# A change to a kernel

A Trainium2 kernel in Tile for eight cores. Each change is traced through the code before it is run; then its result is given, and at the end why.

## The inputs

From the reference program:

~~~python
D_MODEL = 1024
BATCH = 1
SEQ = 1024
DEPTH = 1
CHUNK = 64
HEAD_DIM = 64
RWKV_WIDTH = D_MODEL // 2
RWKV_HEADS = RWKV_WIDTH // HEAD_DIM
SC_WIDTH = D_MODEL // 4
SC_KERNEL = 3
CF_WIDTH = D_MODEL // 4
CF_KERNEL = 31
MIX_WIDTH = RWKV_WIDTH + SC_WIDTH + CF_WIDTH
IN_WIDTH = 3 * RWKV_WIDTH + 3 * SC_WIDTH + 2 * CF_WIDTH
DECAY_RANK = 64
ICLR_RANK = 64
GATE_RANK = 128
FFN_HIDDEN = ((8 * D_MODEL + 3 * 256 - 1) // (3 * 256)) * 256
NORM_EPS = 1e-6
LN_EPS = 1e-5
GN_EPS = 64e-5
kernel_name = "hymba_rwkv7_shortconv_conformer_trunk"
_drawn_inputs = setup_float32
def setup_float32(seed: int = 0) -> dict:
    key = jax.random.key(0)
    ks = iter(jax.random.split(key, 40))
    nrm = lambda shape, s: jax.random.normal(next(ks), shape, jnp.float32) * s
    unif = lambda shape: jax.random.uniform(next(ks), shape, jnp.float32)
    L = DEPTH
    return {
        "x": nrm((BATCH, SEQ, D_MODEL), 1.0),
        "w_in": nrm((L, D_MODEL, IN_WIDTH), D_MODEL ** -0.5),
        "mu_rkv": unif((L, 3 * RWKV_WIDTH)),
        "mu_wag": unif((L, 3, D_MODEL)),
        "w0": nrm((L, RWKV_WIDTH), 0.5),
        "w1": nrm((L, D_MODEL, DECAY_RANK), D_MODEL ** -0.5),
        "w2": nrm((L, DECAY_RANK, RWKV_WIDTH), 0.5 * DECAY_RANK ** -0.5),
        "a0": nrm((L, RWKV_WIDTH), 0.5),
        "a1": nrm((L, D_MODEL, ICLR_RANK), D_MODEL ** -0.5),
        "a2": nrm((L, ICLR_RANK, RWKV_WIDTH), 0.5 * ICLR_RANK ** -0.5),
        "g1": nrm((L, D_MODEL, GATE_RANK), D_MODEL ** -0.5),
        "g2": nrm((L, GATE_RANK, RWKV_WIDTH), GATE_RANK ** -0.5),
        "k_k": 0.85 + nrm((L, RWKV_WIDTH), 0.05),
        "k_a": 1.0 + nrm((L, RWKV_WIDTH), 0.05),
        "r_k": nrm((L, RWKV_HEADS, HEAD_DIM), 0.1),
        "lnx_g": 1.0 + nrm((L, RWKV_WIDTH), 0.05),
        "lnx_b": nrm((L, RWKV_WIDTH), 0.01),
        "sc_conv_w": nrm((L, SC_KERNEL, SC_WIDTH), SC_KERNEL ** -0.5),
        "cf_conv_w": nrm((L, CF_KERNEL, CF_WIDTH), CF_KERNEL ** -0.5),
        "cf_conv_b": nrm((L, CF_WIDTH), 0.01),
        "cf_ln_g": 1.0 + nrm((L, CF_WIDTH), 0.05),
        "cf_ln_b": nrm((L, CF_WIDTH), 0.01),
        "w_o": nrm((L, MIX_WIDTH, D_MODEL), MIX_WIDTH ** -0.5),
        "w_gate": nrm((L, D_MODEL, FFN_HIDDEN), D_MODEL ** -0.5),
        "w_up": nrm((L, D_MODEL, FFN_HIDDEN), D_MODEL ** -0.5),
        "w_down": nrm((L, FFN_HIDDEN, D_MODEL), FFN_HIDDEN ** -0.5),
        "pre_mix_g": 1.0 + nrm((L, D_MODEL), 0.05),
        "post_mix_g": 1.0 + nrm((L, D_MODEL), 0.05),
        "pre_ffn_g": 1.0 + nrm((L, D_MODEL), 0.05),
        "post_ffn_g": 1.0 + nrm((L, D_MODEL), 0.05),
    }
def setup_float32(seed=0):
    import zlib
    import numpy as np
    out = dict(_drawn_inputs(seed))
    spreads = {}
    factors = {'k_k': 64.0,
     'lnx_b': 21.553,
     'cf_conv_b': 7.924,
     'cf_ln_g': 2.705,
     'cf_ln_b': 22.234,
     'w1': 3.142,
     'w2': 3.128,
     'k_a': 3.255,
     'lnx_g': 4.107}
    for name, (base, spread) in spreads.items():
        noise = np.random.default_rng([zlib.crc32(name.encode()), seed]).standard_normal(out[name].shape)
        drawn = base * np.exp(spread * noise) if base else spread * noise
        out[name] = __import__('jax').numpy.asarray(drawn.astype(out[name].dtype))
    for name, factor in factors.items():
        out[name] = (out[name] * factor).astype(out[name].dtype)
    return out
def setup_inputs():
    return {k: jnp.asarray(v).astype(jnp.bfloat16) for k, v in setup_float32(0).items()}
~~~

## The kernel

This version passes the check below. Parts that the changes do not touch are left out, as marked.

~~~python
import numpy as np
import ml_dtypes
from concourse import mybir
from concourse.libnrt import PhysicalAddress, get_dma_mask_from_physical
from concourse.libnrt_rust import logical_to_physical_core_id
import concourse.bass as bass
AF = mybir.ActivationFunctionType
ALU = mybir.AluOpType
BF = mybir.dt.bfloat16
F32 = mybir.dt.float32
AX = mybir.AxisListType
G8 = [list(range(8))]
C8 = ("core_a", "core_b", "hbm")
def input_shard_spec():
    return {
        "w0": (None, C8),
        "a0": (None, C8),
        "k_k": (None, C8),
        "k_a": (None, C8),
        "lnx_g": (None, C8),
        "lnx_b": (None, C8),
        "r_k": (None, C8, None),
# ... lines 23 to 48 left out
    for bs in (16, 32, 64):
# ... lines 50 to 59 left out
def kernel(tc, ins, outs):
    nc = tc.nc
    V, S, PE, PL, SP = nc.vector, nc.scalar, nc.tensor, nc.gpsimd, nc.sync
# ... lines 63 to 69 left out
    pers = tc.alloc_tile_pool(name="pers", bufs=1)
    rw = tc.alloc_tile_pool(name="rw", bufs=1)
    early = tc.alloc_tile_pool(name="early", bufs=1, side="right")
    conv = tc.alloc_tile_pool(name="conv", bufs=1, side="right")
    ps = tc.alloc_tile_pool(name="ps", bufs=6, space=bass.MemoryType.PSUM)
    ps2 = tc.alloc_tile_pool(name="ps2", bufs=2, space=bass.MemoryType.PSUM)
    def T(pool, shape, dt, name, **k):
        return pool.tile(shape, dt, name=name, **k)
    def bank(name):
        return ps.tile([128, 512], F32, name=name, tag="b")
    def bank2(name):
        return ps2.tile([128, 512], F32, name=name, tag="cp")
    def bank2b(name):
        return ps2.tile([128, 1024], BF, name=name, tag="cp")
    def bankb(name):
        return ps.tile([128, 1024], BF, name=name, tag="b")
    ct = T(pers, [128, tab.shape[1]], BF, "ct")
    def cst(n):
        a, b = off[n]
        return ct[:, a:b]
# ... lines 90 to 114 left out
    w0z = T(pers, [128, 64], BF, "w0z")
    wg2 = T(pers, [128, 64], BF, "wg2")
    V.memset(wz2[:], 0.0)
    V.memset(wa2[:], 0.0)
    V.memset(w0z[:], 0.0)
    wrkv = T(early, [128, 8, 192], BF, "wrkv")
    for i in (1, 2, 0):
        SP.dma_start(out=wrkv[:, :, i * 64:(i + 1) * 64],
                     in_=w_in[:, bass.ds(pid * 64 + 512 * i, 64)].rearrange("(p a) n -> p a n", a=8))
    SP.dma_start(out=r2[0:3, 0:64], in_=ins["mu_rkv"][0].rearrange("(q c) -> q c", q=3)[:, bass.ds(pid * 64, 64)])
    SP.dma_start(out=wz2[0:64, :], in_=ins["w2"][0])
    SP.dma_start(out=wa2[64:128, :], in_=ins["a2"][0])
    SP.dma_start(out=w0z[0:1, :], in_=ins["w0"][0].unsqueeze(0))
# ... lines 128 to 132 left out
    def load_r1():
        return [
            PL.dma_start(out=r1[32:40, :], in_=ins["pre_ffn_g"][0].rearrange("(a p) -> a p", p=128)),
            PL.dma_start(out=r1[40:46, :], in_=ins["sc_conv_w"][0].rearrange("k (a p) -> (k a) p", p=128)),
            PL.dma_start(out=r1[46:108, :], in_=ins["cf_conv_w"][0].rearrange("k (a p) -> (k a) p", p=128)),
            PL.dma_start(out=r1[108:110, :], in_=ins["cf_conv_b"][0].rearrange("(a p) -> a p", p=128)),
            PL.dma_start(out=r1[110:112, :], in_=ins["cf_ln_g"][0].rearrange("(a p) -> a p", p=128)),
            PL.dma_start(out=r1[112:114, :], in_=ins["cf_ln_b"][0].rearrange("(a p) -> a p", p=128)),
        ]
# ... lines 142 to 145 left out
    def load_wo():
        l_ = [SP.dma_start(out=wo[:, b, :],
                           in_=ins["w_o"][0][0:512, :].rearrange("(R b p) n -> b R p n", b=4, p=16)[b]) for b in range(4)]
        l_ += [SP.dma_start(out=wo[:, 4 + 2 * b:6 + 2 * b, :],
                            in_=ins["w_o"][0][512 + 256 * b:768 + 256 * b, :].rearrange("(a p) n -> p a n", p=128))
               for b in range(2)]
        l_.append(SP.dma_start(out=gpo[:], in_=ins["post_mix_g"][0].partition_broadcast(128)))
        l_.append(SP.dma_start(out=gpf[:], in_=ins["post_ffn_g"][0].partition_broadcast(128)))
        return l_
    def load_wsc(i):
        return SP.dma_start(out=wsc[:, :, i * 256:(i + 1) * 256],
                            in_=w_in[:, 1536 + i * 256:1536 + (i + 1) * 256].rearrange("(p a) n -> p a n", a=8))
    OG = [(1, 2, 0, 512), (1, 2, 512, 1024), (4, 6, 0, 512), (2, 4, 0, 256), (6, 8, 0, 256), (4, 6, 512, 1024),
          (2, 4, 256, 640), (6, 8, 256, 640), (2, 4, 640, 1024), (6, 8, 640, 1024)]
    HB = [(i * 512, min(2816, (i + 1) * 512)) for i in range(6)]
    def const1(v, name):
        t_ = T(pers, [128, 1], F32, name)
        V.memset(t_[:], v)
        return t_[:]
# ... lines 165 to 170 left out
    def sigmoid(dst, src, shape, name, bias=0.0, pool=rw, scale=-1.0):
        e_ = T(pool, shape, F32, name + "_e")
        S.activation(out=e_[:], in_=src, func=AF.Exp, scale=scale, bias=bias)
        S.activation(out=e_[:], in_=e_[:], func=AF.Ln, bias=1.0)
        S.activation(out=dst, in_=e_[:], func=AF.Exp, scale=-1.0)
# ... lines 176 to 194 left out
    rkv = [T(rw, [128, 4, 128], BF, n) for n in ("r_eo", "k_eo", "v_eo")]
# ... lines 196 to 201 left out
    ET = mybir.EngineType
    def after(d_, name):
        tc.add_manual_dep(d_.ins, name, mybir.DependencyInfo(mybir.DependencyClass.Sync, mybir.DependencyReason.DATA))
# ... lines 205 to 214 left out
    def heat(n):
        for _ in range(n):
            PE.matmul(wb[:], lhsT=zt[:, 0:128], rhs=zt[:], start=True, stop=True)
    heat(10)
    S.activation(out=junk[:, 0:512], in_=xo[:, 0:512], func=AF.Square, accum_out=sso[:, 0:1])
    V.scalar_tensor_tensor(out=jv[:], in0=xo[:, 512:1024], scalar=1.0, in1=xo[:, 512:1024], op0=ALU.mult, op1=ALU.mult,
                           accum_out=ssd[:, 0:1])
    V.tensor_tensor(out=sso[:, 0:1], in0=sso[:, 0:1], in1=ssd[:, 0:1], op=ALU.add)
    V.tensor_copy(out=gf[:], in_=gT)
    V.tensor_copy(out=muf[:], in_=pTb[:, 0:24])
# ... lines 225 to 227 left out
    V.scalar_tensor_tensor(out=gl[:], in0=xl[:], scalar=1.0, in1=xl[:], op0=ALU.mult, op1=ALU.mult, accum_out=sl_[:])
    V.tensor_copy(out=sl2[:], in_=sl_[:])
# ... lines 230 to 234 left out
    V.tensor_scalar(out=dgo[:], in0=idn, scalar1=rso[:, 0:1], scalar2=None, op0=ALU.mult)
# ... lines 236 to 238 left out
    V.scalar_tensor_tensor(out=gl[:], in0=xl[:], scalar=flag[:], in1=gT, op0=ALU.mult, op1=ALU.mult)
    V.tensor_scalar(out=hs[:, :, 1:2], in0=gl[:].unsqueeze(2), scalar1=rl[:], scalar2=None, op0=ALU.mult)
    for n, (a0_, a1_) in enumerate(((0, 2), (4, 6), (6, 8))):
        V.tensor_tensor(out=hs[:, a0_:a1_, 2:130],
                        in0=hb[a0_ // 4][:, (a0_ % 4) * 128:(a0_ % 4 + 2) * 128].rearrange("p (a t) -> p a t", a=2),
                        in1=gT[:, a0_:a1_].unsqueeze(2).to_broadcast([128, 2, 128]), op=ALU.mult)
# ... lines 245 to 248 left out
    def send(c):
        inc = cc.remote_dma_broadcast_einops(hg[c][:].rearrange("p r a t -> p r (a t)"),
                                             hs[:, 2 * c:2 * c + 2, :].rearrange("p a t -> p (a t)"),
                                             remote_sem=cc.sems[c], repeat="R p c -> S p R c")
        cc.wait_inc(cc.sems[c], inc, acquire=[hg[c][:]])
# ... lines 254 to 256 left out
    for d_ in load_r1():
        tc.add_manual_dep(d_.ins, trig_h, mybir.DependencyInfo(mybir.DependencyClass.NoSync, mybir.DependencyReason.DATA))
    pjb = {}
    def proj_mm(q, h, c):
        if c == 0:
            pjb[q, h] = bank("pj%d%d" % (q, h))
        b_ = pjb[q, h]
        for a_ in range(2):
            a = 2 * c + a_
            for p in range(2):
                rhs = hg[c][:].rearrange("p (h i q) a t -> p h q i a t", h=2, q=2)[:, h, p, :, a_, 1:130]
                PE.matmul(b_[p * 64:(p + 1) * 64, 0:258].rearrange("p (c t) -> p c t", t=129),
                          lhsT=wrkv[:, a, q * 64:(q + 1) * 64], rhs=rhs, start=(a == 0), stop=(a == 7))
    def proj_ev(q, h):
        pm = rw.tile([128, 2, 129], BF, name="pm", tag="pm", bufs=2)
        src = pjb[q, h][:, 0:258].rearrange("p (c t) -> p c t", t=129)
        if q == 0:
            S.activation(out=pm[:], in_=src, func=AF.Copy, scale=mu_q[q])
        else:
            V.tensor_scalar(out=pm[:], in0=src, scalar1=mu_q[q], scalar2=None, op0=ALU.mult)
        V.scalar_tensor_tensor(out=rkv[q][:, 2 * h:2 * h + 2, :], in0=src[:, :, 1:129], scalar=omu[q],
                               in1=pm[:, :, 0:128], op0=ALU.mult, op1=ALU.add)
    r_, k_, v_ = [t_[:].rearrange("p i t -> p (i t)") for t_ in rkv]
    def EO(name, dt=BF):
        t_ = T(rw, [128, 512], dt, name)
        return t_
    def eo3(t_):
        return t_.rearrange("p (i t) -> p i t", i=4)
    def lora2(rhs_j, w_, name, mk):
        b2 = mk(name)
        for p in range(2):
            PE.matmul(b2[p * 64:(p + 1) * 64, :].rearrange("p (i t) -> p i t", i=4), lhsT=w_[:],
                      rhs=lall[:, :, rhs_j, :].rearrange("p (i q) t -> p q i t", q=2)[:, p], start=True, stop=True)
        return b2
    def to_tok(src3, name):
        b2 = bankb("tt" + name)
        for i in range(4):
            PE.transpose(b2[:, i * 128:(i + 1) * 128], src3[:, i, :], idn)
        return b2
    def diag(eng, j):
        return eng.tensor_scalar(out=dg[:, j, :], in0=idn, scalar1=pT[:, 40 + j:41 + j], scalar2=1.0, op0=ALU.mult, op1=ALU.mult)
# ... lines 298 to 303 left out
    cu = T(rw, [128, 2, 128], BF, "cu")
    xq = T(rw, [128, 2, 128], BF, "xq")
    rc = T(rw, [128, 128], F32, "rc")
    cst_ = {}
    def v3c(b2, n):
        return b2[:, 0:2 * n].rearrange("p (c t) -> p c t", c=2)
    def proj(i, cbs=(0, 1)):
        if 0 in cbs:
            cst_[i] = bank2("sc%d" % i)
        b2 = cst_[i]
        for cb_ in cbs:
            for a in range(8):
                PE.matmul(b2[:, cb_ * 160:(cb_ + 1) * 160], lhsT=wsc[:, a, i * 256 + cb_ * 128:i * 256 + cb_ * 128 + 128],
                          rhs=hTo[:, a, :], start=(a == 0), stop=(a == 7))
        return v3c(b2, 160)
    def conv_a():
        S.activation(out=sgc_e[:], in_=sgc_e[:], func=AF.Ln, bias=1.0)
        S.activation(out=sgc_e[:], in_=sgc_e[:], func=AF.Exp, scale=-1.0)
    def conv_b():
        V.tensor_tensor(out=uc[:], in0=v3c(cst_[3], 160), in1=sgc_e[:], op=ALU.mult)
    def conv_c():
        S.copy(out=us[:], in_=proj(2))
    def conv_e():
        V.tensor_tensor(out=us[:], in0=v3c(cst_[1], 160), in1=us[:], op=ALU.mult)
    def conv_g():
        S.copy(out=gbs[:], in_=v3c(cst_[0], 160)[:, :, 32:160])
    def conv_h():
        b2 = bank2("cvs")
        for cb_ in range(2):
            for k in range(3):
                PE.matmul(b2[:, cb_ * 128:(cb_ + 1) * 128], lhsT=dg[:, k * 2 + cb_, :], rhs=us[:, cb_, 30 + k:158 + k],
                          start=(k == 0), stop=(k == 2))
        V.tensor_tensor(out=scT[:], in0=v3c(b2, 128), in1=gbs[:], op=ALU.mult)
    cvl = [(cb_, k) for cb_ in range(2) for k in range(31)]
    def conv_i(n):
        if "cvc" not in cst_:
            cst_["cvc"] = bank2("cvc")
        for _ in range(n):
            if not cvl:
                return
            cb_, k = cvl.pop(0)
            PE.matmul(cst_["cvc"][:, cb_ * 128:(cb_ + 1) * 128], lhsT=dg[:, 6 + k * 2 + cb_, :], rhs=uc[:, cb_, 2 + k:130 + k],
                      start=(k == 0), stop=(k == 30))
    def conv_j():
        for cb_ in range(2):
            S.activation(out=cu[:, cb_, :], in_=cst_["cvc"][:, cb_ * 128:(cb_ + 1) * 128], func=AF.Identity,
                         bias=pT[:, 108 + cb_:109 + cb_])
    def conv_mean(src, name):
        b2 = bank(name)
        for cb_ in range(2):
            PE.matmul(b2[:, 0:128], lhsT=cst("mean"), rhs=src[:, cb_, :], start=(cb_ == 0), stop=(cb_ == 1))
        return b2
    def conv_k(b2):
        V.tensor_tensor(out=xc[:], in0=cu[:], in1=b2[:, 0:128].unsqueeze(1).to_broadcast([128, 2, 128]), op=ALU.subtract)
        S.activation(out=xq[:], in_=xc[:], func=AF.Square)
    def conv_l(b2):
        S.activation(out=rc[:], in_=b2[:, 0:128], func=AF.Ln, bias=eps_ln)
        S.activation(out=rc[:], in_=rc[:], func=AF.Exp, scale=-0.5)
    def conv_m():
        PL.tensor_tensor(out=xc[:], in0=xc[:], in1=rc[:].unsqueeze(1).to_broadcast([128, 2, 128]), op=ALU.mult)
    def conv_n1():
        for cb_ in range(2):
            S.activation(out=xc[:, cb_, :], in_=xc[:, cb_, :], func=AF.Identity, scale=pT[:, 110 + cb_:111 + cb_],
                         bias=pT[:, 112 + cb_:113 + cb_])
    def conv_n2():
        S.activation(out=sl_e[:], in_=xc[:], func=AF.Exp, scale=-1.0)
        S.activation(out=sl_e[:], in_=sl_e[:], func=AF.Ln, bias=1.0)
        S.activation(out=sl_e[:], in_=sl_e[:], func=AF.Exp, scale=-1.0)
    def conv_o():
        V.tensor_tensor(out=cfT[:], in0=xc[:], in1=sl_e[:], op=ALU.mult)
    kp = EO("kp")
    sq, tk, aE2, Bt, k2, Kt = EO("sq"), EO("tk"), EO("aE2"), EO("Bt"), EO("k2"), EO("Kt")
    E1, E2, E3, aa, gg = EO("E1"), EO("E2"), EO("E3"), EO("aa"), EO("gg")
    ri = EO("ri", F32)
    ze = T(rw, [128, 512], F32, "ze")
    ae = T(rw, [128, 512], F32, "ae")
# ... lines 380 to 383 left out
    AR = T(rw, [128, 4, 256], BF, "AR")
# ... lines 385 to 388 left out
    V.tensor_tensor(out=dhT[:], in0=hs[:, :, 1:129], in1=hs[:, :, 2:130], op=ALU.subtract)
    V.tensor_tensor(out=ww1[:], in0=ww[:], in1=pTb[:, 0:8].unsqueeze(2).to_broadcast([128, 8, 64]), op=ALU.mult)
    V.tensor_tensor(out=wa1[:], in0=wa[:], in1=pTb[:, 8:16].unsqueeze(2).to_broadcast([128, 8, 64]), op=ALU.mult)
    lh, lg_ps = bank2("lh"), bank("lg")
    for a in range(8):
        PE.matmul(lg_ps[:, 0:128], lhsT=wg1[:, a, :], rhs=hs[:, a, 2:130], start=(a == 0), stop=False)
# ... lines 395 to 402 left out
    V.tensor_copy(out=r2[:, 64:128], in_=r2[:, 0:64])
    PE.transpose(b1[:, 128:144], r2[:], idn[0:16, 0:16])
    V.tensor_copy(out=p2[:], in_=b1[:, 128:144])
    mu_q = [p2[:, i:i + 1] for i in range(3)]
    a0_, kk_, ka_, rk_, lg_, lb_ = [p2[:, i:i + 1] for i in (4, 5, 6, 7, 8, 9)]
    for i in range(3):
        V.tensor_scalar(out=p3[:, i:i + 1], in0=mu_q[i], scalar1=-1.0, scalar2=1.0, op0=ALU.mult, op1=ALU.add)
    V.tensor_scalar(out=p3[:, 3:4], in0=a0_, scalar1=-1.0, scalar2=None, op0=ALU.mult)
    V.tensor_scalar(out=p3[:, 4:5], in0=kk_, scalar1=-1.0, scalar2=None, op0=ALU.mult)
    V.tensor_scalar(out=p3[:, 5:6], in0=ka_, scalar1=-1.0, scalar2=1.0, op0=ALU.mult, op1=ALU.add)
    omu = [p3[:, i:i + 1] for i in range(3)]
    na0, nkk, omka = p3[:, 3:4], p3[:, 4:5], p3[:, 5:6]
    sigmoid(tw[:], lh[0:64, 0:128], [64, 128], "tw", pool=early, scale=-2.0)
    sigmoid(lsend[:, 1, :], lg_ps[:, 0:128], [128, 128], "tg", pool=early)
    V.tensor_copy(out=lsend[64:128, 0, :], in_=lh[64:128, 0:128])
    V.tensor_scalar(out=lsend[0:64, 0, :], in0=tw[:], scalar1=2.0, scalar2=-1.0, op0=ALU.mult, op1=ALU.add)
    inc = cc.remote_dma_broadcast_einops(lall[:].rearrange("p r j c -> p r (j c)"),
                                         lsend[:].rearrange("p j c -> p (j c)"),
# ... lines 421 to 428 left out
    after(SP.dma_start(out=ct[:, 642:], in_=tab_d[:, 642:]), trig_a)
# ... lines 430 to 434 left out
    for bs in (16, 32, 64):
        Zfs[bs] = T(rw, [128, 8, 128], BF, "Zf%d" % bs)
        tc.add_manual_dep(PL.memset(Zfs[bs][:], 0.0).ins, trig_l,
                          mybir.DependencyInfo(mybir.DependencyClass.NoSync, mybir.DependencyReason.DATA))
    S.copy(out=hTo[:, :, 32:160], in_=hs[:, :, 2:130])
    for c in range(3):
        if c == 2:
# ... lines 442 to 444 left out
            dgl = [j for j in range(68) if j % 2 == 0]
            for j in dgl[:4]:
                diag(V, j)
            dgl = dgl[4:]
            for j in range(1, 68, 2):
                tc.add_manual_dep(diag(PL, j).ins, trig_l, mybir.DependencyInfo(mybir.DependencyClass.NoSync, mybir.DependencyReason.DATA))
        for q in (1, 2, 0):
            for h in range(2):
                proj_mm(q, h, c)
    bh = bank2("trh")
    S.activation(out=junk[0:32, :], in_=xh[:], func=AF.Square, accum_out=sso[0:32, 1:2])
    S.activation(out=rso[0:32, 1:2], in_=sso[0:32, 1:2], func=AF.Ln, scale=1.0 / 1024, bias=eps_rms[0:32])
    S.activation(out=rso[0:32, 1:2], in_=rso[0:32, 1:2], func=AF.Exp, scale=-0.5)
    V.tensor_scalar(out=dgh[:], in0=idn[0:32, 0:32], scalar1=rso[0:32, 1:2], scalar2=flag[0:32], op0=ALU.mult, op1=ALU.mult)
# ... lines 459 to 462 left out
    for c8 in range(8):
        PE.matmul(zb[:, c8 * 64:(c8 + 1) * 64], lhsT=lall[:, c8, 0, :], rhs=wz2[:], start=True, stop=False)
        PE.matmul(zb[:, c8 * 64:(c8 + 1) * 64], lhsT=cst("one"), rhs=w0z[:], start=False, stop=True)
    for a in range(8):
        PE.matmul(bh[:, a * 32:(a + 1) * 32], lhsT=xh3[:, a, :], rhs=dgh[:], start=True, stop=True)
    V.tensor_tensor(out=hTo[:, :, 0:32], in0=bh[:, 0:256].rearrange("p (a t) -> p a t", a=8),
                    in1=gT.unsqueeze(2).to_broadcast([128, 8, 32]), op=ALU.mult)
    for q in (1, 2, 0):
        if q == 0:
            ab = lora2(0, wa2, "ab", bank2)
        for h in range(2):
            proj_mm(q, h, 3)
    S.activation(out=ze[:], in_=zb[:], func=AF.Exp, scale=-1.0)
    S.activation(out=ze[:], in_=ze[:], func=AF.Ln, bias=1.0)
    S.activation(out=sg[:].rearrange("p c j -> p (c j)"), in_=ze[:], func=AF.Exp, scale=-1.0, bias=mhalf)
    S.activation(out=ae[:], in_=ab[:], func=AF.Exp, scale=-1.0, bias=na0)
    for h in range(2):
        proj_ev(1, h)
    V.tensor_scalar(out=kp[:], in0=k_, scalar1=nkk, scalar2=None, op0=ALU.mult)
    cex = bank("cex")
    for c in range(8):
        p, i = c % 2, c // 2
        PE.matmul(cex[p * 64:(p + 1) * 64, i * 128:(i + 1) * 128], lhsT=sg[:, c, :], rhs=cst("tex"), start=True, stop=True)
    S.activation(out=sq[:], in_=k_, func=AF.Square, scale=nkk)
    S.activation(out=E3[:], in_=cex[:], func=AF.Exp)
    proj(4, (0,))
    ssk = bank("ssk")
    PE.matmul(ssk[:], lhsT=cst("blk"), rhs=sq[:], start=True, stop=True)
    S.activation(out=ri[:], in_=ssk[:], func=AF.Ln)
    S.activation(out=ri[:], in_=ri[:], func=AF.Exp, scale=-0.5)
    for h in range(2):
        proj_ev(2, h)
    cin = bank("cin")
    for c in range(8):
        p, i = c % 2, c // 2
        PE.matmul(cin[p * 64:(p + 1) * 64, i * 128:(i + 1) * 128], lhsT=sg[:, c, :], rhs=cst("tin"), start=True, stop=True)
    S.activation(out=ae[:], in_=ae[:], func=AF.Ln, bias=1.0)
    proj(4, (1,))
    b_ = to_tok(rkv[2][:], "v")
    b3 = b_[:, 0:512].rearrange("p (c j) -> p c j", j=64)
    V.scalar_tensor_tensor(out=tk[:], in0=ri[:], scalar=1e12, in1=kp[:], op0=ALU.min, op1=ALU.mult)
    V.tensor_tensor(out=AR[:, :, 0:128], in0=eo3(tk[:]), in1=eo3(E3[:]), op=ALU.mult)
    S.activation(out=aa[:], in_=ae[:], func=AF.Exp, scale=-1.0)
    for h in range(2):
        proj_ev(0, h)
    S.activation(out=E2[:], in_=cin[:], func=AF.Exp, scale=-1.0)
    S.activation(out=E1[:], in_=cin[:], func=AF.Exp)
    dnp = bank("dnp")
    hl = cst("hl")
    for c in range(8):
        p, i = c % 2, c // 2
        o_ = dnp[p * 64:(p + 1) * 64, i:i + 1]
        if c > 0:
            PE.matmul(o_, lhsT=sg[:, c - 1, :], rhs=hl[:, 0:1], start=True, stop=False)
        PE.matmul(o_, lhsT=sg[:, c, :], rhs=hl[:, 1:2], start=(c == 0), stop=True)
    gb = lora2(1, wg2, "gb", bank)
    proj(3)
    V.tensor_tensor(out=aE2[:], in0=aa[:], in1=E2[:], op=ALU.mult)
    V.scalar_tensor_tensor(out=Bt[:], in0=tk[:], scalar=-1.0, in1=aE2[:], op0=ALU.mult, op1=ALU.mult)
    V.tensor_tensor(out=AR[:, :, 128:256], in0=eo3(r_), in1=eo3(E1[:]), op=ALU.mult)
    S.activation(out=Dn[:], in_=dnp[:, 0:4], func=AF.Exp)
    S.activation(out=sgc_e[:], in_=v3c(cst_[4], 160), func=AF.Exp, scale=-1.0)
    S.copy(out=gg[:], in_=gb[:])
    Lm = T(rw, [128, 8, 128], BF, "Lm")
    D1 = T(rw, [128, 8, 128], BF, "D1")
    E1m = T(rw, [128, 8, 128], BF, "E1m")
    ArbT = T(rw, [128, 8, 128], BF, "ArbT")
    AKT = T(rw, [128, 8, 2, 128], BF, "AKT")
# ... lines 531 to 533 left out
    U = T(rw, [128, 8, 128], BF, "U")
# ... lines 535 to 539 left out
    W = T(rw, [128, 8, 128], BF, "W")
    MT = T(rw, [128, 4, 64], BF, "MT")
    ND = T(rw, [128, 4, 64], F32, "ND")
    RW = T(rw, [128, 4, 128], BF, "RW")
    rk2, BG, G2 = EO("rk2"), EO("BG"), EO("G2")
    q = T(rw, [128, 4, 64], BF, "q")
    mrecv = T(pers, [128, 4, 128], BF, "mrecv")
# ... lines 547 to 550 left out
    ym = T(rw, [128, 512], BF, "ym")
    s16 = cst("s16")
    b16 = cst("b16").rearrange("p (b j) -> p b j", j=16).unsqueeze(1)
    suiu = ct[:, off["su"][0]:off["iu"][1]]
    def par4(t_, p, i0=0, i1=4):
        return t_.rearrange("p (i q) t -> p q i t", q=2)[:, p, i0:i1]
    def cb(n, k):
        a = cst(n)
        return a.unsqueeze(1).to_broadcast([128, k, a.shape[1]])
    def level(dst, prods, nm):
        for h in range(2):
            b2 = bank(nm + str(h))
            for i in range(4):
                c = 4 * h + i
                PE.matmul(b2[:, i * 128:(i + 1) * 128], lhsT=prods[0][:, c, :], rhs=prods[1][:, c, :], start=True, stop=True)
            src = b2[:].rearrange("p (i t) -> p i t", i=4)
            V.tensor_copy(out=dst[:, 4 * h:4 * h + 2, :], in_=src[:, 0:2])
            S.copy(out=dst[:, 4 * h + 2:4 * h + 4, :], in_=src[:, 2:4])
    def clevel(dst, l_, src, nm, add):
        b2 = bank(nm)
        for c in range(8):
            o_ = b2[:, c * 16:(c + 1) * 16]
            PE.matmul(o_, lhsT=l_[:, c, :], rhs=s16 if src is None else src[:, c, :], start=True, stop=(add is None))
            if add is not None:
                PE.matmul(o_, lhsT=idn, rhs=s16 if add is True else add[:, c, :], start=False, stop=True)
        S.copy(out=dst[:], in_=b2[:, 0:128].rearrange("p (c j) -> p c j", j=16))
    def fill_g2(p, h):
        rows = slice(p * 64, (p + 1) * 64)
        b2 = bank("g2%d%d" % (p, h))
        for i in range(2):
            PE.matmul(b2[:, i * 256:(i + 1) * 256], lhsT=eo3(Kt[:])[rows, 2 * h + i, :], rhs=AR[rows, 2 * h + i, :], start=True, stop=True)
        o_ = par4(AKT[:].rearrange("p c k t -> p c (k t)"), p, 2 * h, 2 * h + 2)
        S.copy(out=o_, in_=b2[:].rearrange("p (i t) -> p i t", i=2))
        PL.tensor_tensor(out=o_, in0=o_, in1=suiu.unsqueeze(1).to_broadcast([128, 2, 256]), op=ALU.mult)
    def fill_tok(src, dst, name):
        b_ = to_tok(src, name)
        V.tensor_copy(out=dst, in_=b_[:, 0:512].rearrange("p (c j) -> p c j", j=64))
    def mix_part(j0, n, k=4):
        for j in range(j0, j0 + k):
            kb = (4, 5, 6, 7, 0, 1, 2, 3)[j]
            lhs = scT[:, kb - 4, :] if kb in (4, 5) else cfT[:, kb - 6, :] if kb in (6, 7) else mrecv[:, kb, :]
            PE.matmul(mixp[n][:], lhsT=lhs, rhs=wo[:, kb, n * 512:(n + 1) * 512], start=(j == 0), stop=(j == 7))
    def warm(n, name):
        wb = bank(name)
        for _ in range(n):
            PE.matmul(wb[:], lhsT=idn, rhs=ct[:, 0:512], start=True, stop=True)
    g3 = []
    for p in (0, 1):
        rows = slice(p * 64, (p + 1) * 64)
        b2 = bank("g3%d" % p)
        g3.append(b2[:].rearrange("p (i t) -> p i t", i=4))
        for i in range(4):
            PE.matmul(b2[:, i * 128:(i + 1) * 128], lhsT=AR[rows, i, 0:128], rhs=eo3(Bt[:])[rows, i, :], start=True, stop=True)
    S.copy(out=par4(Lm[:], 0), in_=g3[0])
    V.tensor_tensor(out=par4(D1[:], 1), in0=g3[1], in1=cb("d16", 4), op=ALU.mult)
    S.copy(out=par4(Lm[:], 1), in_=g3[1])
    V.tensor_tensor(out=par4(D1[:], 0), in0=par4(Lm[:], 0), in1=cb("d16", 4), op=ALU.mult)
    for p in range(2):
        rows = slice(p * 64, (p + 1) * 64)
        for h in range(2):
            b2 = bank("g1%d%d" % (p, h))
            for i in range(2):
                PE.matmul(b2[:, i * 256:(i + 1) * 256], lhsT=eo3(Bt[:])[rows, 2 * h + i, :], rhs=AR[rows, 2 * h + i, :], start=True, stop=True)
            b23 = b2[:].rearrange("p (i t) -> p i t", i=2)
            V.tensor_tensor(out=par4(E1m[:], p, 2 * h, 2 * h + 2), in0=b23[:, :, 0:128], in1=cb("e16", 2), op=ALU.mult)
            o_ = par4(ArbT[:], p, 2 * h, 2 * h + 2)
            S.copy(out=o_, in_=b23[:, :, 128:256])
            last_iu = PL.tensor_tensor(out=o_, in0=o_, in1=cb("iu", 2), op=ALU.mult).ins.name
    for j in dgl[6:]:
        tc.add_manual_dep(diag(PL, j).ins, last_iu, mybir.DependencyInfo(mybir.DependencyClass.NoSync, mybir.DependencyReason.DATA))
    conv_a()
    proj(2)
    level(D2, (E1m, D1), "d2")
    level(E2m, (D1, E1m), "e2")
    S.copy(out=us[:], in_=v3c(cst_[2], 160))
    clevel(Ucs[0], D1, None, "uc1", True)
    level(D4, (E2m, D2), "d4")
    conv_b()
    proj(1, (0,))
    clevel(Ucs[1], D2, Ucs[0], "uc2", Ucs[0])
    V.tensor_scalar(out=k2[:], in0=aa[:], scalar1=ka_, scalar2=omka, op0=ALU.mult, op1=ALU.add)
    V.tensor_tensor(out=k2[:], in0=k2[:], in1=k_, op=ALU.mult)
    V.tensor_tensor(out=Kt[:], in0=k2[:], in1=E2[:], op=ALU.mult)
    proj(1, (1,))
    conv_e()
    V.tensor_reduce(out=vsum[:], in_=b3, axis=AX.X, op=ALU.add)
    V.tensor_scalar(out=vsum[:], in0=vsum[:], scalar1=1.0 / 64, scalar2=None, op0=ALU.mult)
    V.tensor_tensor(out=vt[:], in0=b3, in1=vsum[:].unsqueeze(2).to_broadcast([128, 8, 64]), op=ALU.subtract)
    clevel(Ucs[2], D4, Ucs[1], "uc4", Ucs[1])
    proj(0, (0,))
# ... lines 641 to 644 left out
    fill_g2(0, 1)
    conv_g()
    for h in range(4):
        cs = slice(2 * h, 2 * h + 2)
        (PL if h == 3 else V).tensor_tensor(out=U[:, cs].rearrange("p c (b j) -> p c b j", j=16), in1=b16.to_broadcast([128, 2, 8, 16]),
                                            in0=Ucs[4][:, cs].unsqueeze(2).to_broadcast([128, 2, 8, 16]), op=ALU.mult)
    V.scalar_tensor_tensor(out=rk2[:], in0=r_, scalar=rk_, in1=k2[:], op0=ALU.mult, op1=ALU.mult)
    for bs in (16, 32, 64):
        nb = 64 // bs
        Zf = Zfs[bs]
        Zv = Zf[:].rearrange("p c (b q j) -> p c b q j", q=2, j=bs)[:, :, :, 1, :]
        Uo = U[:].rearrange("p c (b q j) -> p c b q j", q=2, j=bs)
        To = Tm[:].rearrange("p c (b q j) -> p c b q j", q=2, j=bs)
        mz = cst("mz%d" % bs).rearrange("p (b j) -> p b j", j=bs).unsqueeze(1).to_broadcast([128, 4, nb, bs])
        for h in range(2):
            cs = slice(4 * h, 4 * h + 4)
            b2 = bank("z%d%d" % (bs, h))
            for i in range(4):
                PE.matmul(b2[:, i * 64:(i + 1) * 64].rearrange("p (b j) -> p b j", j=bs), lhsT=Lm[:, 4 * h + i, :],
                          rhs=Uo[:, 4 * h + i, :, 1, :], start=True, stop=True)
            V.tensor_tensor(out=Zv[:, cs], in0=b2[:, 0:256].rearrange("p (c b j) -> p c b j", b=nb, j=bs), in1=mz, op=ALU.mult)
        if bs == 16:
            for j in dgl[:6]:
                diag(V, j)
            b8 = [bankb("t8%d" % h) for h in range(2)]
            for h in range(2):
                for i in range(4):
                    PE.transpose(b8[h][:, i * 128:(i + 1) * 128], U[:, 4 * h + i, :], idn)
                S.copy(out=Tm[:, 4 * h:4 * h + 4], in_=b8[h][:, 0:512].rearrange("p (c t) -> p c t", c=4))
            conv_h()
            bon = bank("bon")
            PE.matmul(bon[:], lhsT=cst("blk"), rhs=rk2[:], start=True, stop=True)
            V.tensor_tensor(out=BG[:], in0=bon[:], in1=v_, op=ALU.mult)
            V.scalar_tensor_tensor(out=BG[:], in0=BG[:], scalar=lb_, in1=gg[:], op0=ALU.add, op1=ALU.mult)
            V.tensor_scalar(out=G2[:], in0=gg[:], scalar1=lg_, scalar2=None, op0=ALU.mult)
        if bs == 32:
            conv_i(14)
        if bs == 64:
            conv_i(8)
        if bs == 32:
            fill_tok(AR[:, :, 0:128], Rt[:, :, 0:64], "a")
        if bs == 64:
            b_ = bank("akv")
            for c in range(8):
                PE.matmul(b_[:, c * 64:(c + 1) * 64], lhsT=AKT[:, c, 0, :], rhs=vt[:, c, :], start=True, stop=True)
            V.tensor_copy(out=Rt[:, :, 64:128], in_=b_[:].rearrange("p (c j) -> p c j", j=64))
        for h in range(2):
            cs = slice(4 * h, 4 * h + 4)
            b3 = bank("du%d%d" % (bs, h))
            for i in range(4):
                c = 4 * h + i
                o_ = b3[:, i * 64:(i + 1) * 64].rearrange("p (b j) -> p b j", j=bs)
                PE.matmul(o_, lhsT=Tm[:, c, :], rhs=Zv[:, c], start=True, stop=False)
                PE.matmul(o_, lhsT=idn, rhs=Uo[:, c, :, 1, :], start=False, stop=True)
            S.copy(out=Uo[:, cs, :, 1, :], in_=b3[:, 0:256].rearrange("p (c b j) -> p c b j", b=nb, j=bs))
        if bs < 64:
            for h in range(2):
                cs = slice(4 * h, 4 * h + 4)
                b4 = bank("dt%d%d" % (bs, h))
                for i in range(4):
                    c = 4 * h + i
                    o_ = b4[:, i * 64:(i + 1) * 64].rearrange("p (b j) -> p b j", j=bs)
                    PE.matmul(o_, lhsT=Zf[:, c, :], rhs=To[:, c, :, 0, :], start=True, stop=False)
                    PE.matmul(o_, lhsT=idn, rhs=To[:, c, :, 0, :], start=False, stop=True)
                fill_g2(1, h) if bs == 16 else conv_i(4)
                V.tensor_copy(out=To[:, cs, :, 0, :], in_=b4[:, 0:256].rearrange("p (c b j) -> p c b j", b=nb, j=bs))
    fill_tok(eo3(Bt[:]), Btok[:], "b")
    fill_tok(eo3(Kt[:]), Ktok[:], "k")
    level(W, (U, Rt), "w")
    conv_i(16)
    mtb, nbk, rwb = bank("mtb"), bank("nbk"), bank("rwb")
    for c in range(7):
        p, i = (c + 1) % 2, (c + 1) // 2
        o_ = nbk[p * 64:(p + 1) * 64, i * 64:(i + 1) * 64]
        PE.matmul(o_, lhsT=Btok[:, c, :], rhs=W[:, c, 64:128], start=True, stop=False)
        PE.matmul(o_, lhsT=Ktok[:, c, :], rhs=vt[:, c, :], start=False, stop=True)
# ... lines 721 to 723 left out
    for c in range(8):
        p, i = c % 2, c // 2
        PE.matmul(rwb[p * 64:(p + 1) * 64, i * 128:(i + 1) * 128], lhsT=W[:, c, 0:64], rhs=ArbT[:, c, :], start=True, stop=True)
    conv_i(len(cvl))
    conv_j()
    conv.release()
    early.release()
    gup = tc.alloc_tile_pool(name="gup", bufs=1, side="right", reuse_waits="tile")
    og = [T(gup, [128, r1_ - r0_, c1_ - c0_], BF, "og%d" % n) for n, (r0_, r1_, c0_, c1_) in enumerate(OG)]
    wgt, wup = [None] * 6, [None] * 6
    for i in range(5, -1, -1):
        for nm, lst in (("w_up", wup), ("w_gate", wgt)):
            lst[i] = gup.tile([128, 8, HB[i][1] - HB[i][0]], BF, name="%s%d" % (nm, i))
    def load_gu(i):
        a, b = HB[i]
        return [SP.dma_start(out=lst[i][:], in_=ins[nm][0][:, a:b].rearrange("(a p) n -> p a n", p=128))
                for nm, lst in (("w_gate", wgt), ("w_up", wup))]
# ... lines 741 to 743 left out
    V.tensor_tensor(out=ND[64:128], in0=nb3[64:128], in1=Dn[64:128].unsqueeze(2).to_broadcast([64, 4, 64]), op=ALU.mult)
    V.tensor_copy(out=q[64:128, 0, :], in_=ND[64:128, 0, :])
    V.tensor_tensor(out=MT[:], in0=mtb[:, 0:256].rearrange("p (i j) -> p i j", j=64), in1=cb("eye", 4), op=ALU.add)
    V.tensor_tensor(out=ND[0:64, 1:4], in0=nb3[0:64, 1:4], in1=Dn[0:64, 1:4].unsqueeze(2).to_broadcast([64, 3, 64]), op=ALU.mult)
    def step(c):
        p, i = c % 2, c // 2
        rows = slice(p * 64, (p + 1) * 64)
        cp = bank("cp")
        np_, ni = (c + 1) % 2, (c + 1) // 2
        nrows = slice(np_ * 64, (np_ + 1) * 64)
        PE.matmul(cp[nrows, 0:64], lhsT=MT[rows, i, :], rhs=q[rows, i, :], start=True, stop=True)
        V.scalar_tensor_tensor(out=q[nrows, ni, :], in0=cp[nrows, 0:64], scalar=Dn[nrows, ni:ni + 1],
                               in1=ND[nrows, ni, :], op0=ALU.mult, op1=ALU.add)
    def y_mm(c, ybs):
        p, i = c % 2, c // 2
        rows = slice(p * 64, (p + 1) * 64)
        o_ = ybs[p][:, (i % 2) * 64:(i % 2) * 64 + 64]
        PE.matmul(o_, lhsT=ArbT[:, c, :], rhs=W[:, c, 64:128], start=True, stop=False)
        PE.matmul(o_, lhsT=AKT[:, c, 1, :], rhs=vt[:, c, :], start=False, stop=(c == 0))
        if c > 0:
            PE.matmul(o_, lhsT=RW[rows, i, :], rhs=q[rows, i, :], start=False, stop=True)
    def half(t_, h, p):
        return t_[:, 256 * h:256 * h + 256].rearrange("p (i q j) -> p q i j", q=2, j=64)[:, p]
    def post1(h, ybs):
        for p in range(2):
            S.activation(out=half(ysq, h, p), in_=ybs[p][:, 0:128].rearrange("p (i j) -> p i j", j=64), func=AF.Square)
    def post2(h):
        ss4, rs4 = ssy[:, 4 * h:4 * h + 4], rsy[:, 4 * h:4 * h + 4]
        V.tensor_reduce(out=ss4, in_=ysq[:, 256 * h:256 * h + 256].rearrange("p (c j) -> p c j", j=64), axis=AX.X, op=ALU.add)
        S.activation(out=rs4, in_=ss4, func=AF.Ln, scale=1.0 / 64, bias=eps_gn)
        S.activation(out=rs4, in_=rs4, func=AF.Exp, scale=-0.5)
    def post3(h, ybs):
        rs4 = rsy[:, 4 * h:4 * h + 4]
        for p in range(2):
            V.tensor_tensor(out=half(yn, h, p), in0=ybs[p][:, 0:128].rearrange("p (i j) -> p i j", j=64),
                            in1=rs4.rearrange("p (i q) -> p q i", q=2)[:, p].unsqueeze(2).to_broadcast([128, 2, 64]), op=ALU.mult)
        b2 = bankb("yT%d" % h)
        for i in range(2):
            PE.transpose(b2[:, i * 128:(i + 1) * 128], yn[:, 256 * h + i * 128:256 * h + (i + 1) * 128], idn)
        return b2
    def post4(h, b2):
        hs = slice(256 * h, 256 * h + 256)
        V.tensor_tensor(out=ym[:, hs], in0=b2[:, 0:256], in1=G2[:, hs], op=ALU.mult)
        for p in range(2):
            rows = slice(p * 64, (p + 1) * 64)
            o_ = msend[:].rearrange("p (i q) t -> p q i t", q=2)[:, p, 2 * h:2 * h + 2, :]
            V.tensor_tensor(out=o_, in0=eo3(ym[:])[rows, 2 * h:2 * h + 2, :], in1=eo3(BG[:])[rows, 2 * h:2 * h + 2, :], op=ALU.add)
    yb0 = [bank("yb0%d" % p) for p in range(2)]
    def rw_out(h):
        V.tensor_tensor(out=RW[:, 2 * h:2 * h + 2], in0=rwb[:].rearrange("p (i t) -> p i t", i=4)[:, 2 * h:2 * h + 2],
                        in1=AR[:, 2 * h:2 * h + 2, 128:256], op=ALU.add)
    step(1)
    rw_out(0)
    y_mm(0, yb0)
    step(2)
    rw_out(1)
    y_mm(1, yb0)
    step(3)
    cm = conv_mean(cu, "cmean")
    y_mm(2, yb0)
    step(4)
    conv_k(cm)
    y_mm(3, yb0)
    post1(0, yb0)
    step(5)
    yb1 = [bank("yb1%d" % p) for p in range(2)]
    y_mm(4, yb1)
    step(6)
    y_mm(5, yb1)
    cv = conv_mean(xq, "cvar")
    post2(0)
    y_mm(6, yb1)
    y_mm(7, yb1)
    post1(1, yb1)
    conv_l(cv)
    mixp = [bank2("mix0"), bank2("mix1")]
    mix_part(0, 0, 1)
    mix_part(0, 1, 1)
    t0 = post3(0, yb0)
    post2(1)
    post4(0, t0)
    mix_part(1, 0, 1)
    mix_part(1, 1, 1)
    warm(2, "wm2")
    t1 = post3(1, yb1)
    conv_m()
    conv_n1()
    conv_n2()
    post4(1, t1)
    conv_o()
    warm(3, "wm0")
    mix_part(2, 0, 2)
# ... lines 836 to 849 left out
    late = tc.alloc_tile_pool(name="late", bufs=1, reuse_waits="tile")
    wdn = []
    for i, (a, b) in enumerate(HB):
        nb = (b - a) // 128
        t_ = late.tile([128, nb, 1024], BF, name="wdn%d" % i)
# ... lines 855 to 857 left out
    def rms_tail(banks, nm, also=None):
        ss = T(late, [128, 2], F32, nm + "ss")
        jk = late.tile([128, 2, 512], BF, name=nm + "jk", tag="jk")
        rs = T(late, [128, 1], F32, nm + "rs")
        bs_ = T(late, [128, 1], F32, nm + "bs")
        for n in range(2):
            S.activation(out=jk[:, n, :], in_=banks[n], func=AF.Square, accum_out=ss[:, n:n + 1])
            if n == 1:
                V.tensor_scalar(out=bs_[:], in0=ss[:, 0:1], scalar1=1.0 / 1024, scalar2=1e-6, op0=ALU.mult, op1=ALU.add)
            if also is not None:
                also(n)
# ... lines 869 to 878 left out
        V.scalar_tensor_tensor(out=x1b[:, n, :], in0=x1[:, n, :], scalar=rsm[:, 0:1], in1=xo[:, n * 512:(n + 1) * 512],
                               op0=ALU.mult, op1=ALU.add)
    for n in range(len(OG)):
        d_ = PL.memset(og[n][:], 0.0)
        tc.add_manual_dep(d_.ins, trig, mybir.DependencyInfo(mybir.DependencyClass.NoSync, mybir.DependencyReason.DATA))
# ... lines 884 to 886 left out
        b_ = bankb("trh2%d" % n)
# ... lines 888 to 890 left out
        V.tensor_tensor(out=h2T[:, 4 * n:4 * n + k_n, :], in0=b_[:, 0:k_n * 128].rearrange("p (a t) -> p a t", a=k_n),
                        in1=gpre2[:, 4 * n:4 * n + k_n].unsqueeze(2).to_broadcast([128, k_n, 128]), op=ALU.mult)
# ... lines 893 to 896 left out
    V.tensor_scalar(out=dgr[:], in0=idn, scalar1=rs[:, 0:1], scalar2=None, op0=ALU.mult)
    rsB = T(late, [128, 128], F32, "rsB")
    for n in range(2):
        V.scalar_tensor_tensor(out=x1[:, n, :], in0=x1[:, n, :], scalar=rsm[:, 0:1], in1=xo[:, n * 512:(n + 1) * 512],
                               op0=ALU.mult, op1=ALU.add)
    V.tensor_scalar(out=gpf[:], in0=gpf[:], scalar1=32.0, scalar2=None, op0=ALU.mult)
    man.__exit__(None, None, None)
    fT = T(late, [128, 22, 128], BF, "fT")
    fo = [ps2.tile([128, 512], F32, name="fo%d" % n, tag="cp") for n in range(2)]
    for i, (a, b) in enumerate(HB):
# ... lines 907 to 913 left out
        sf = late.tile([128, 512], F32, name="sf", tag="sf", bufs=2)
# ... lines 915 to 918 left out
        sg_ = late.tile([128, 512], F32, name="sgp", tag="sgp", bufs=1)
        rb3 = rsB[:].unsqueeze(1).to_broadcast([128, nb, 128])
        sf3, sg3 = [t_[:, 0:nb * 128].rearrange("p (m t) -> p m t", t=128) for t_ in (sf, sg_)]
        V.tensor_tensor(out=sg3, in0=gbk[:, 0:nb * 128].rearrange("p (m t) -> p m t", t=128), in1=rb3, op=ALU.mult)
        S.activation(out=sf[:, 0:nb * 128], in_=sg_[:, 0:nb * 128], func=AF.Silu)
        V.tensor_tensor(out=sf3, in0=sf3, in1=rb3, op=ALU.mult)
        V.tensor_tensor(out=fT[:, 4 * i:4 * i + nb, :], in0=ubk[:, 0:nb * 128].rearrange("p (m t) -> p m t", t=128),
                        in1=sf[:, 0:nb * 128].rearrange("p (m t) -> p m t", t=128), op=ALU.mult)
# ... lines 927 to 941 left out
        V.tensor_tensor(out=tmf[:, n, :], in0=fo[n][:], in1=gpf[:, n * 512:(n + 1) * 512], op=ALU.mult)
    NP = 4
# ... lines 944 to 946 left out
        V.scalar_tensor_tensor(out=ob2[:, n, :], in0=tmf2[:, n, :], scalar=frs[:, 0:1], in1=x12[:, n, :], op0=ALU.mult, op1=ALU.add)
# ... lines 948 to 966 left out
    def put(n):
        r0_, r1_, c0_, c1_ = OG[n]
        SP.dma_start(out=out[r0_ * 128:r1_ * 128, c0_:c1_].rearrange("(r p) c -> p r c", p=128), in_=og[n][:])
# ... lines 970 to 978 left out
~~~

## The check

Each version is built for the chip and then run in the instruction-level simulator with its race detector on. The run must end, and the outputs must be finite and agree with the reference within bounds. A version can fail by a data race, a semaphore race, a deadlock, NaN or inf, wrong values, a read of memory that it has not written, or a refusal by the build. The simulator fills memory that was never written with NaN and refuses most reads of bytes that still belong to an earlier tile. Tile gives a tile its slot at its first write; tiles of one tag take their slots in the order in which the code first writes them, while other ready work may be reordered; a deadlock over slots is found when the kernel is built.

## Change 1, to the kernel above

~~~diff
--- before.py
+++ after.py
@@ -118,7 +118,7 @@
     V.memset(wa2[:], 0.0)
     V.memset(w0z[:], 0.0)
     wrkv = T(early, [128, 8, 192], BF, "wrkv")
-    for i in (1, 2, 0):
+    for i in (1, 0, 2):
         SP.dma_start(out=wrkv[:, :, i * 64:(i + 1) * 64],
                      in_=w_in[:, bass.ds(pid * 64 + 512 * i, 64)].rearrange("(p a) n -> p a n", a=8))
     SP.dma_start(out=r2[0:3, 0:64], in_=ins["mu_rkv"][0].rearrange("(q c) -> q c", q=3)[:, bass.ds(pid * 64, 64)])
@@ -270,7 +270,7 @@
     def proj_ev(q, h):
         pm = rw.tile([128, 2, 129], BF, name="pm", tag="pm", bufs=2)
         src = pjb[q, h][:, 0:258].rearrange("p (c t) -> p c t", t=129)
-        if q == 0:
+        if (q, h) == (2, 1):
             S.activation(out=pm[:], in_=src, func=AF.Copy, scale=mu_q[q])
         else:
             V.tensor_scalar(out=pm[:], in0=src, scalar1=mu_q[q], scalar2=None, op0=ALU.mult)
@@ -353,8 +353,9 @@
         for cb_ in range(2):
             PE.matmul(b2[:, 0:128], lhsT=cst("mean"), rhs=src[:, cb_, :], start=(cb_ == 0), stop=(cb_ == 1))
         return b2
-    def conv_k(b2):
+    def conv_k1(b2):
         V.tensor_tensor(out=xc[:], in0=cu[:], in1=b2[:, 0:128].unsqueeze(1).to_broadcast([128, 2, 128]), op=ALU.subtract)
+    def conv_k2():
         S.activation(out=xq[:], in_=xc[:], func=AF.Square)
     def conv_l(b2):
         S.activation(out=rc[:], in_=b2[:, 0:128], func=AF.Ln, bias=eps_ln)
@@ -448,7 +449,7 @@
             dgl = dgl[4:]
             for j in range(1, 68, 2):
                 tc.add_manual_dep(diag(PL, j).ins, trig_l, mybir.DependencyInfo(mybir.DependencyClass.NoSync, mybir.DependencyReason.DATA))
-        for q in (1, 2, 0):
+        for q in (1, 0, 2):
             for h in range(2):
                 proj_mm(q, h, c)
     bh = bank2("trh")
@@ -467,8 +468,8 @@
         PE.matmul(bh[:, a * 32:(a + 1) * 32], lhsT=xh3[:, a, :], rhs=dgh[:], start=True, stop=True)
     V.tensor_tensor(out=hTo[:, :, 0:32], in0=bh[:, 0:256].rearrange("p (a t) -> p a t", a=8),
                     in1=gT.unsqueeze(2).to_broadcast([128, 8, 32]), op=ALU.mult)
-    for q in (1, 2, 0):
-        if q == 0:
+    for q in (1, 0, 2):
+        if q == 2:
             ab = lora2(0, wa2, "ab", bank2)
         for h in range(2):
             proj_mm(q, h, 3)
@@ -491,23 +492,20 @@
     S.activation(out=ri[:], in_=ssk[:], func=AF.Ln)
     S.activation(out=ri[:], in_=ri[:], func=AF.Exp, scale=-0.5)
     for h in range(2):
-        proj_ev(2, h)
+        proj_ev(0, h)
     cin = bank("cin")
     for c in range(8):
         p, i = c % 2, c // 2
         PE.matmul(cin[p * 64:(p + 1) * 64, i * 128:(i + 1) * 128], lhsT=sg[:, c, :], rhs=cst("tin"), start=True, stop=True)
     S.activation(out=ae[:], in_=ae[:], func=AF.Ln, bias=1.0)
     proj(4, (1,))
-    b_ = to_tok(rkv[2][:], "v")
-    b3 = b_[:, 0:512].rearrange("p (c j) -> p c j", j=64)
     V.scalar_tensor_tensor(out=tk[:], in0=ri[:], scalar=1e12, in1=kp[:], op0=ALU.min, op1=ALU.mult)
     V.tensor_tensor(out=AR[:, :, 0:128], in0=eo3(tk[:]), in1=eo3(E3[:]), op=ALU.mult)
     S.activation(out=aa[:], in_=ae[:], func=AF.Exp, scale=-1.0)
-    for h in range(2):
-        proj_ev(0, h)
     S.activation(out=E2[:], in_=cin[:], func=AF.Exp, scale=-1.0)
     S.activation(out=E1[:], in_=cin[:], func=AF.Exp)
-    dnp = bank("dnp")
+    proj_ev(2, 0)
+    dnp = ssk
     hl = cst("hl")
     for c in range(8):
         p, i = c % 2, c // 2
@@ -520,6 +518,7 @@
     V.tensor_tensor(out=aE2[:], in0=aa[:], in1=E2[:], op=ALU.mult)
     V.scalar_tensor_tensor(out=Bt[:], in0=tk[:], scalar=-1.0, in1=aE2[:], op0=ALU.mult, op1=ALU.mult)
     V.tensor_tensor(out=AR[:, :, 128:256], in0=eo3(r_), in1=eo3(E1[:]), op=ALU.mult)
+    proj_ev(2, 1)
     S.activation(out=Dn[:], in_=dnp[:, 0:4], func=AF.Exp)
     S.activation(out=sgc_e[:], in_=v3c(cst_[4], 160), func=AF.Exp, scale=-1.0)
     S.copy(out=gg[:], in_=gb[:])
@@ -620,6 +619,8 @@
         tc.add_manual_dep(diag(PL, j).ins, last_iu, mybir.DependencyInfo(mybir.DependencyClass.NoSync, mybir.DependencyReason.DATA))
     conv_a()
     proj(2)
+    b_ = to_tok(rkv[2][:], "v")
+    b3 = b_[:, 0:512].rearrange("p (c j) -> p c j", j=64)
     level(D2, (E1m, D1), "d2")
     level(E2m, (D1, E1m), "e2")
     S.copy(out=us[:], in_=v3c(cst_[2], 160))
@@ -648,7 +649,6 @@
         cs = slice(2 * h, 2 * h + 2)
         (PL if h == 3 else V).tensor_tensor(out=U[:, cs].rearrange("p c (b j) -> p c b j", j=16), in1=b16.to_broadcast([128, 2, 8, 16]),
                                             in0=Ucs[4][:, cs].unsqueeze(2).to_broadcast([128, 2, 8, 16]), op=ALU.mult)
-    V.scalar_tensor_tensor(out=rk2[:], in0=r_, scalar=rk_, in1=k2[:], op0=ALU.mult, op1=ALU.mult)
     for bs in (16, 32, 64):
         nb = 64 // bs
         Zf = Zfs[bs]
@@ -671,14 +671,10 @@
                 for i in range(4):
                     PE.transpose(b8[h][:, i * 128:(i + 1) * 128], U[:, 4 * h + i, :], idn)
                 S.copy(out=Tm[:, 4 * h:4 * h + 4], in_=b8[h][:, 0:512].rearrange("p (c t) -> p c t", c=4))
+        if bs == 32:
+            V.scalar_tensor_tensor(out=rk2[:], in0=r_, scalar=rk_, in1=k2[:], op0=ALU.mult, op1=ALU.mult)
             conv_h()
-            bon = bank("bon")
-            PE.matmul(bon[:], lhsT=cst("blk"), rhs=rk2[:], start=True, stop=True)
-            V.tensor_tensor(out=BG[:], in0=bon[:], in1=v_, op=ALU.mult)
-            V.scalar_tensor_tensor(out=BG[:], in0=BG[:], scalar=lb_, in1=gg[:], op0=ALU.add, op1=ALU.mult)
-            V.tensor_scalar(out=G2[:], in0=gg[:], scalar1=lg_, scalar2=None, op0=ALU.mult)
-        if bs == 32:
-            conv_i(14)
+            conv_i(8)
         if bs == 64:
             conv_i(8)
         if bs == 32:
@@ -711,6 +707,10 @@
     fill_tok(eo3(Bt[:]), Btok[:], "b")
     fill_tok(eo3(Kt[:]), Ktok[:], "k")
     level(W, (U, Rt), "w")
+    bon = bank("bon")
+    PE.matmul(bon[:], lhsT=cst("blk"), rhs=rk2[:], start=True, stop=True)
+    V.tensor_scalar(out=G2[:], in0=gg[:], scalar1=lg_, scalar2=None, op0=ALU.mult)
+    V.tensor_tensor(out=BG[:], in0=bon[:], in1=v_, op=ALU.mult)
     conv_i(16)
     mtb, nbk, rwb = bank("mtb"), bank("nbk"), bank("rwb")
     for c in range(7):
@@ -802,31 +802,34 @@
     cm = conv_mean(cu, "cmean")
     y_mm(2, yb0)
     step(4)
-    conv_k(cm)
+    conv_k1(cm)
     y_mm(3, yb0)
     post1(0, yb0)
     step(5)
+    V.scalar_tensor_tensor(out=BG[:, 0:256], in0=BG[:, 0:256], scalar=lb_, in1=gg[:, 0:256], op0=ALU.add, op1=ALU.mult)
+    conv_k2()
     yb1 = [bank("yb1%d" % p) for p in range(2)]
     y_mm(4, yb1)
+    post2(0)
     step(6)
+    cv = conv_mean(xq, "cvar")
     y_mm(5, yb1)
-    cv = conv_mean(xq, "cvar")
-    post2(0)
     y_mm(6, yb1)
     y_mm(7, yb1)
+    t0 = post3(0, yb0)
+    conv_l(cv)
     post1(1, yb1)
-    conv_l(cv)
     mixp = [bank2("mix0"), bank2("mix1")]
     mix_part(0, 0, 1)
     mix_part(0, 1, 1)
-    t0 = post3(0, yb0)
     post2(1)
+    conv_m()
     post4(0, t0)
+    V.scalar_tensor_tensor(out=BG[:, 256:512], in0=BG[:, 256:512], scalar=lb_, in1=gg[:, 256:512], op0=ALU.add, op1=ALU.mult)
     mix_part(1, 0, 1)
     mix_part(1, 1, 1)
     warm(2, "wm2")
     t1 = post3(1, yb1)
-    conv_m()
     conv_n1()
     conv_n2()
     post4(1, t1)
~~~

### Trace

1. The hunks, in order.
 - `wrkv` DMA order becomes i = 1, 0, 2.
 - `proj_ev`: the ScalarE form of `pm` is used for (2, 1) only. The tag is `pm`, with 2 slots.
 - `conv_k` splits into `conv_k1` (`xc`) and `conv_k2` (`xq`).
 - The `proj_mm` order becomes 1, 0, 2 for c = 0..2 and for c = 3; `ab` is guarded by q == 2.
 - `proj_ev(0, h)` moves up, `proj_ev(2, 0)` and `proj_ev(2, 1)` move down, and `dnp = ssk`.
 - `to_tok(rkv[2])` and `b3` move after `proj(2)`.
 - `rk2` and `conv_h` go to bs == 32, where `conv_i(14)` becomes `conv_i(8)`.
 - `bon`, `G2` and the first `BG` move after `level(W, ...)`; the second `BG` operation splits into two halves.
 - In the tail, `post2(0)`, `cv`, `post3(0)`, `conv_l` and `conv_m` move.

2. `wrkv`: the three DMAs still cover columns 0:64, 64:128 and 128:192, each from source offset `512 * i`. Every `lhsT=wrkv[:, a, q * 64:(q + 1) * 64]` has its writer.

3. Projection banks. Pool `ps` has 6 slots of tag `b`. First writes at c = 0 are pj10, pj11, pj00, pj01, pj20, pj21, which takes all six. c = 1, 2 and 3 only accumulate into them, with stop at a = 7. Does anything need a seventh `b` slot before an evacuation? `bh` and `ab` come from `ps2`. The allocation of `zb` is left out. `ab` is still made just before the last q, as before. The next printed `bank` is `cex`, written after `proj_ev(1, h)` has released pj10 and pj11. No cycle there.

4. Slots through the exponentials. `cex` and `ssk` take the two freed slots. `proj_ev(0, h)` precedes `cin` and frees pj00 and pj01, so `cin` has a slot. At `gb` the live set is at most cex, ssk/dnp, cin, pj20 and pj21, five of six, so `gb` fits. pj21 is read by `proj_ev(2, 1)`, which needs nothing from `gb` or g3.

5. `dnp = ssk`. Can the matmuls overwrite `ssk` before `S.activation(out=ri[:], in_=ssk[:], func=AF.Ln)` reads it? Both are accesses to one tile and the read comes first in the code, so a write-after-read dependency is recorded. That Ln needs only the `ssk` matmul, already issued on PE. Old bits: c = 0 uses start=True on partitions 0-63, and c = 1 begins with start=True on 64-127. For each later c > 0 the first matmul starts and the second accumulates into the same column at once, so another group's clear cannot fall between. `Dn` reads columns 0:4. Column i is written for both p, so all eight places are fresh. No stale `ssk` sum survives in them.

6. `proj_ev`. The `pm` tiles are (1,0), (1,1), (0,0), (0,1), (2,0), (2,1). The last takes the slot of (0,1), whose reader is an earlier VectorE operation. In order, ScalarE writes `pm` for (2,1) after E1 and VectorE's combine waits for that; ScalarE waits on no later VectorE work. `func=AF.Copy` with `scale=mu_q[q]` now uses p2 column 2 instead of 0, the same kind of [128,1] operand, from SBUF. On VectorE, q = 0 has one PSUM input and a pointer scalar, which is legal.

7. Readers of r and v. `AR[:, :, 128:256]` reads `r_` after both `proj_ev(0, h)`. `to_tok(rkv[2][:], "v")` comes after both halves of q = 2. `v_` next feeds `BG`, later still. Is `b3` or `b_` read between the old and new places? The g3 and g1 blocks use `b2` and `b23`; no printed line reads either name. First reads are `vsum` and `vt`, after the new definition. `du` rebinds `b3` only later.

8. The `ttv` bank is now held from `proj(2)` to `vt`. Meanwhile d2, e2, uc1, d4, uc2 and uc4 use the other five slots; each level's two banks are evacuated by VectorE and ScalarE copies that precede `vt` or do not depend on it. Previously `ttv` was held for longer, over g3 and g1 too. No slot cycle forms.

9. bs == 32. `rk2` reads `r_`, `k2` and `rk_`, all written; its only printed reader is `bon`, later. `conv_h` reads `us` (from `conv_e`), `gbs` (from `conv_g`) and dg 0..5, written earlier. In `ps2`, `cvs` is first written before `cvc`, as before; sc1 and sc0 have been read by `conv_e` and `conv_g`. `cvc` count: 8 + 4 + 4 at bs 32, 8 at bs 64, 16 after `bon`, total 40 of 62; `conv_i(len(cvl))` issues the other 22 before `conv_j`. The even diagonals of `dgl[:6]` are written by VectorE at bs == 16, before the first tap. The cb 1 start clears the bank's bits only after cb 0 has had all 31 taps. Both `us` and `uc` are last read before `conv.release()`.

10. `bon`: w0 and w1 are evacuated by their copies and `bon` by the `BG` multiply. Then mtb, nbk and rwb follow with slots available. `BG` becomes `(bon * v + lb) * gg` in two halves: 0:256 before `post4(0)`, which reads `eo3(BG)[.., 0:2, :]`, that is columns 0:256; 256:512 before `post4(1)`, which reads 256:512. Each half is updated exactly once. `G2` precedes both uses.

11. Tail order. `conv_k1` writes `xc`, `conv_k2` reads it into `xq`, and `cv` reads `xq` after. `conv_l` writes `rc`; `conv_m` follows and overwrites `xc` after `conv_k2`'s read. `conv_m` on GpSimd has only SBUF operands. `post2(0)` follows `post1(0)`, and `post3(0)` follows `post2(0)`.

12. Tail slots: at `cvar` live are yb00, yb01, yb10, cp6 and cvar, five; yb11 makes six while cp6 drains. yT0 needs a slot: cp6's is freed by step(6)'s VectorE update, and the yb0 pair is freed by the `yn` multiplies. Could those multiplies wait on PE work behind yT0? They need `rs4`, from `post2(0)`, from `ysq`, from y_mm(3), all earlier on PE. `cvar` is freed by `conv_l`, whose only input is its own matmuls. In-order VectorE: `post2(0)`'s reduce sits before step(6)'s update and waits on ScalarE's `post1(0)`, which needs nothing from step(6). No cycle.

13. Left out: the start of the scheduling context closed by `man.__exit__`, the `zb` allocation, and lines 641 to 644; none is needed to close the points above except unseen bank use. The riskiest new access is the `dnp` write into `ssk`, closed by the tracked Ln read of the same tile and by start=True per group. The forecast is a pass, with remaining doubt on slots around unseen lines.

Verdict before the run: it passes the check (chance of passing: 90 in 100).

### Result

The version passed the check.

## Why change 1 passed

A near version read memory that it had not written, or went out of bounds:

~~~text
concourse.bass_interp.WorkerFailure: Worker process crashed during simulation: 1 (exit code 1), 2 (exit code 1), 4 (exit code 1), 5 (exit code 1), 6 (exit code 1), 7 (exit code 1), 8 (exit code 1)
Worker 1 raised RuntimeError: Attempt to read data for sbuf tensor AR_299 (id: 91) accessed memory that's uninitialized
(The other workers' errors are in this exception's `raised`, and on stderr.)
~~~

From that version to this one:

~~~diff
--- before.py
+++ after.py
@@ -500,4 +500,6 @@
     S.activation(out=ae[:], in_=ae[:], func=AF.Ln, bias=1.0)
     proj(4, (1,))
+    V.scalar_tensor_tensor(out=tk[:], in0=ri[:], scalar=1e12, in1=kp[:], op0=ALU.min, op1=ALU.mult)
+    V.tensor_tensor(out=AR[:, :, 0:128], in0=eo3(tk[:]), in1=eo3(E3[:]), op=ALU.mult)
     S.activation(out=aa[:], in_=ae[:], func=AF.Exp, scale=-1.0)
     S.activation(out=E2[:], in_=cin[:], func=AF.Exp, scale=-1.0)
@@ -620,6 +622,4 @@
     b_ = to_tok(rkv[2][:], "v")
     b3 = b_[:, 0:512].rearrange("p (c j) -> p c j", j=64)
-    V.scalar_tensor_tensor(out=tk[:], in0=ri[:], scalar=1e12, in1=kp[:], op0=ALU.min, op1=ALU.mult)
-    V.tensor_tensor(out=AR[:, :, 0:128], in0=eo3(tk[:]), in1=eo3(E3[:]), op=ALU.mult)
     level(D2, (E1m, D1), "d2")
     level(E2m, (D1, E1m), "e2")
~~~

The change moves many producers and consumers around `AR`, `tk`, `rkv` and `b3`, and the easiest break is a consumer left ahead of its producer. The `to_tok(rkv[2][:], "v")` and `b3` lines moved to after `proj(2)`, and the lines that stood beside them, `V.scalar_tensor_tensor(out=tk[:], ...)` and `V.tensor_tensor(out=AR[:, :, 0:128], ...)`, must not move with them.

In this version they stay after `proj(4, (1,))`. So `tk` exists before `Bt` multiplies it, and columns 0:128 of `AR` exist before the g3 loop uses `lhsT=AR[rows, i, 0:128]` and the g1 loop uses `rhs=AR[rows, 2 * h + i, :]`.

The near version put both lines below `b3`, after the g3 and g1 loops. In code order only `AR[:, :, 128:256]` is written before those loops, and the message names `AR_299` as uninitialized. Most likely the first reader to fail was a g3 matmul; the message names only the tensor. `Bt` would also have read `tk` unwritten, yet the message does not name `tk`.

The rule comes from the code and the check: Tile derives dependencies from the written order, so a read written before its producer does not wait for that producer.

On a chip. No chip run of this version is shown, and a pass in the simulator leaves that open.

The trace in hindsight. The forecast was right. Step 8 lists uc4 among the banks used while `ttv` is held until `vt`; in code order uc4 comes after `vt`, but on another engine, and its conclusion that no slot cycle forms stands. The decisive risk was only half closed: step 7 checked `AR[:, :, 128:256]`, `rkv[2]` and `b3`, but no step named the writer of `AR[:, :, 0:128]` or of `tk`, which did not move and whose readers come later. Recounted: `cvc` taps 8 + 8 + 8 + 16 = 40, with 22 left of 62; six projection banks; eight `dnp` places. The pass settles the doubts over slots, since a deadlock over slots is found when the kernel is built, and those over the `ssk` reuse for the simulator only; step 13 rested on left-out lines, as it said.

To carry over. When a block is moved later past its neighbours, check for each line in it, and each line it stood beside, that every slice and name is still written, in code order, before its first reader, half by half for a tile filled in two parts.
